# A change to a kernel

A Trainium2 kernel in Tile for eight cores. Each change is traced through the code before it is run; then its result is given, and at the end why.

## The inputs

From the reference program:

~~~python
D_MODEL = 2048
BATCH = 1
SEQ = 512
DEPTH = 1
DEC_BATCH = 1
DEC_SEQ = 256
PAST_LEN = 128
MIX_WIDTH = D_MODEL
ATTN_HEAD_DIM = 128
ATTN_WIDTH = MIX_WIDTH // 2
ATTN_HEADS = ATTN_WIDTH // ATTN_HEAD_DIM
DILATED_PATTERNS = ((128, 1), (512, 4), (2048, 16))
ATTN_BLOCK = 64
DN_KEY_DIM = 128
DN_VAL_DIM = 128
DN_VAL_WIDTH = MIX_WIDTH - ATTN_WIDTH
DN_HEADS = DN_VAL_WIDTH // DN_VAL_DIM
DN_KEY_WIDTH = DN_HEADS * DN_KEY_DIM
DN_CONV_CH = 2 * DN_KEY_WIDTH + DN_VAL_WIDTH
CONV_WIDTH = 5
CHUNK = 64
N_DIR = 2
PROJ_SIZES = (ATTN_WIDTH, ATTN_WIDTH, ATTN_WIDTH, ATTN_WIDTH,
              DN_KEY_WIDTH, DN_KEY_WIDTH, DN_VAL_WIDTH, DN_VAL_WIDTH,
              N_DIR * DN_HEADS, N_DIR * DN_HEADS)
PROJ_WIDTH = sum(PROJ_SIZES)
NORM_EPS = 1e-6
NEG_BIG = -1e30
kernel_name = 'hybrid_dilated_attn_gated_deltanet_encoder'
_drawn_inputs = setup_float32
def setup_float32(seed: int = 0) -> dict:
    key = jax.random.key(0)
    ks = jax.random.split(key, 11)
    f32 = jnp.float32
    x_prompt = jax.random.normal(ks[0], (BATCH, SEQ, D_MODEL), f32)
    x_sample = jax.random.normal(ks[1], (DEC_BATCH, DEC_SEQ, D_MODEL), f32)
    norm_in_gain = 1.0 + 0.02 * jax.random.normal(ks[2], (DEPTH, D_MODEL), f32)
    w_in = jax.random.normal(ks[3], (DEPTH, D_MODEL, PROJ_WIDTH), f32) * (D_MODEL ** -0.5)
    conv_w = jax.random.normal(ks[4], (DEPTH, CONV_WIDTH, DN_CONV_CH), f32) * (CONV_WIDTH ** -0.5)
    a_log = jnp.log(jax.random.uniform(ks[5], (DEPTH, N_DIR, DN_HEADS), f32, minval=1.0, maxval=16.0))
    dt = jnp.exp(jax.random.uniform(ks[6], (DEPTH, N_DIR, DN_HEADS), f32,
                                    minval=float(np.log(1e-3)), maxval=float(np.log(1e-1))))
    dt_bias = dt + jnp.log(-jnp.expm1(-dt))
    delta_norm_gain = 1.0 + 0.02 * jax.random.normal(ks[7], (DEPTH, DN_VAL_DIM), f32)
    w_out = jax.random.normal(ks[8], (DEPTH, MIX_WIDTH, D_MODEL), f32) * (MIX_WIDTH ** -0.5)
    final_norm_gain = 1.0 + 0.02 * jax.random.normal(ks[9], (D_MODEL,), f32)
    return {'x_prompt': x_prompt, 'x_sample': x_sample, 'norm_in_gain': norm_in_gain, 'w_in': w_in,
            'conv_w': conv_w, 'a_log': a_log, 'dt_bias': dt_bias, 'delta_norm_gain': delta_norm_gain,
            'w_out': w_out, 'final_norm_gain': final_norm_gain}
def setup_float32(seed=0):
    import zlib
    import numpy as np
    out = dict(_drawn_inputs(seed))
    spreads = {}
    factors = {'norm_in_gain': 4.217, 'delta_norm_gain': 6.963, 'final_norm_gain': 2.786}
    for name, (base, spread) in spreads.items():
        noise = np.random.default_rng([zlib.crc32(name.encode()), seed]).standard_normal(out[name].shape)
        drawn = base * np.exp(spread * noise) if base else spread * noise
        out[name] = jnp.asarray(drawn.astype(out[name].dtype))
    for name, factor in factors.items():
        out[name] = (out[name] * factor).astype(out[name].dtype)
    return out
def setup_inputs():
    return {k: jnp.asarray(v).astype(jnp.bfloat16) for k, v in setup_float32(0).items()}
~~~

## The kernel

This version passes the check below. Parts that the changes do not touch are left out, as marked.

~~~python
import math
import numpy as np
import concourse.bass as bass
from concourse import mybir
BF = mybir.dt.bfloat16
F32 = mybir.dt.float32
ALU = mybir.AluOpType
ACT = mybir.ActivationFunctionType
D = 2048
KT = 16
NT = 6
NINST = 12
BIG = 1e30
def input_shard_spec():
    return {}
def _np_bf16(a):
    import ml_dtypes
    return np.ascontiguousarray(a).astype(ml_dtypes.bfloat16)
def _bias_strips():
    p = np.arange(128)[:, None]
    f = np.arange(896)[None, :]
    d = np.abs(f - 384 - p)
    c = (d <= 64).astype(np.float64) + ((d % 4 == 0) & (d <= 256)) + ((d % 16 == 0) & (d <= 1024))
    strips = []
    for h in range(8):
        slope = 2.0 ** (-(h + 1))
        v = np.where(c > 0, -slope * d + np.log(np.maximum(c, 1)), -BIG) * math.sqrt(128.0)
        strips.append(v)
    return np.stack(strips).astype(np.float32)
def _merge_masks():
    p = np.arange(128)[:, None]
    f = np.arange(128)[None, :]
    out = np.zeros((2, 7, 128, 128))
    for li, b in enumerate([1, 2, 4, 8, 16, 32, 64]):
        same = (p // (2 * b)) == (f // (2 * b))
        plow = (p // b) % 2
        flow = (f // b) % 2
        out[0, li] = same & (plow == 1) & (flow == 0)
        out[1, li] = same & (plow == 0) & (flow == 1)
    return out
def kernel(tc, ins, outs):
    nc = tc.nc
    pid = nc.partition_id()
    V, S, G, PE = nc.vector, nc.scalar, nc.gpsimd, nc.tensor
    p = np.arange(128)[:, None]
    f = np.arange(128)[None, :]
    strips_d = nc.inline_tensor(_bias_strips(), name="c_strips")
    f32c = np.zeros((128, 2, 128), np.float32)
# ... lines 49 to 51 left out
    mm = _merge_masks()
    bfc = np.zeros((128, 7, 128))
    bfc[:, 0] = p == f
    bfc[:, 1] = 1.0
    bfc[:, 2] = p <= f
    bfc[:, 3] = p >= f
    bfc[:, 4] = (p // 32) == (f // 32)
    bfc[:, 5] = mm[1, 5]
    bfc[:, 6] = mm[0, 5]
    bfc_d = nc.inline_tensor(_np_bf16(bfc), name="c_bf")
    ident_d = nc.inline_tensor(_np_bf16(np.eye(128)), name="c_id")
    cmp_c = np.zeros((128, 11, 32))
    cmp_c[:, 0] = (p % 32) == f[:, :32]
    for d in range(2):
        for li in range(5):
            full = mm[d, li]
            for q in range(4):
                blk = full[q * 32:(q + 1) * 32, q * 32:(q + 1) * 32]
                cmp_c[q * 32:(q + 1) * 32, 1 + d * 5 + li] = blk.T if li == 0 else -blk
    cmp_d = nc.inline_tensor(_np_bf16(cmp_c), name="c_cmp")
    x_p, x_s, w_in, conv_w = ins["x_prompt"], ins["x_sample"], ins["w_in"], ins["conv_w"]
    w_out = ins["w_out"]
    def xrows(t):
        return x_p[0, t * 128:(t + 1) * 128, :] if t < 4 else x_s[0, (t - 4) * 128:(t - 3) * 128, :]
    ctx = []
    def pool(**kw):
        cm = tc.tile_pool(**kw)
        ctx.append(cm)
        return cm.__enter__()
    C = pool(name="const", bufs=1)
    X = pool(name="xw", bufs=1)
    R3 = pool(name="rot", bufs=6)
    psA = pool(name="psA", bufs=4, space=bass.MemoryType.PSUM)
    psB = pool(name="psB", bufs=4, space=bass.MemoryType.PSUM)
    def bank(dtype=F32, pl=None):
        pl = pl or psB
        n = 512 if dtype == F32 else 1024
        return pl.tile([128, n], dtype, name="bk")
    wblk = {}
    G_AQ, G_AK, G_AV, G_AG, G_DQ, G_DK, G_DV, G_DG = range(8)
    SLOT = {G_AV: 4096, G_DG: 8192, G_AG: 12288, G_AQ: 16384, G_AK: 20480, G_DK: 24576, G_DQ: 28672, G_DV: 32768}
    def load_w(g):
        w = X.tile([128, KT, 128], BF, name=f"w{g}", offset=SLOT[g])
        nc.sync.dma_start(out=w[:], in_=w_in[0, :, bass.ds(pid * 128 + g * 1024, 128)].rearrange("(k p) c -> p k c", p=128))
        wblk[g] = w
    xraw = X.tile([128, KT, 768], BF, name="xraw", offset=0)
    PAIRS = ((512, x_s, 0), (0, x_p, 0), (256, x_p, 256))
    def load_xT(pi, kh):
        lo, src, r0 = PAIRS[pi]
        nc.sync.dma_start_transpose(out=xraw[:, kh * 8:(kh + 1) * 8, lo:lo + 256],
                                    in_=src[0, r0:r0 + 256, kh * 1024:(kh + 1) * 1024])
    idt = C.tile([128, 128], BF, name="idt")
    nc.sync.dma_start(out=idt[:], in_=ident_d[:, :])
    ident = idt[:]
    rows_t = C.tile([32, 128], BF, name="rows")
    nc.sync.dma_start(out=rows_t[0:16, :], in_=ins["norm_in_gain"][0, :].rearrange("(k c) -> k c", c=128))
    load_w(G_DK)
    load_xT(0, 0)
    load_xT(0, 1)
    load_xT(1, 0)
    load_xT(1, 1)
    load_xT(2, 0)
    load_xT(2, 1)
    for g in range(3):
        nc.sync.dma_start(out=rows_t[16 + g * 5:21 + g * 5, :], in_=conv_w[0, :, bass.ds(pid * 128 + g * 1024, 128)])
    nc.sync.dma_start(out=rows_t[31:32, :], in_=ins["delta_norm_gain"][:, :])
    wab = C.tile([128, KT, 32], BF, name="wab")
    nc.sync.dma_start(out=wab[:], in_=w_in[0, :, 8192:8224].rearrange("(k p) c -> p k c", p=128))
    al_t = C.tile([128, 2, 8], BF, name="al")
    nc.sync.dma_start(out=al_t[:], in_=ins["a_log"][0:1, :, :].broadcast_to([128, 2, 8]))
    dt_t = C.tile([128, 2, 8], BF, name="dt")
    nc.sync.dma_start(out=dt_t[:], in_=ins["dt_bias"][0:1, :, :].broadcast_to([128, 2, 8]))
    load_w(G_DQ)
    bfc_t = C.tile([128, 7, 128], BF, name="bfc")
    nc.sync.dma_start(out=bfc_t[:], in_=bfc_d[:, :, :])
    f32c_t = C.tile([128, 2, 128], F32, name="f32c")
    nc.sync.dma_start(out=f32c_t[:], in_=f32c_d[:, :, :])
    cmp_t = C.tile([128, 11, 32], BF, name="cmp")
    nc.sync.dma_start(out=cmp_t[:], in_=cmp_d[:, :, :])
    load_w(G_DV)
    for g in (G_AQ, G_AK, G_AV):
        load_w(g)
    strip = C.tile([128, 896], F32, name="strip")
    nc.sync.dma_start(out=strip[:], in_=strips_d[bass.ds(pid, 1), :, :].rearrange("o p f -> p (o f)"))
    for g in (G_AG, G_DG):
        load_w(g)
    xres = C.tile([128, NT, 256], BF, name="xres")
    nc.sync.dma_start(out=xres[:, 0:4, :], in_=x_p[0, :, bass.ds(pid * 256, 256)].rearrange("(t p) c -> p t c", p=128))
    nc.sync.dma_start(out=xres[:, 4:6, :], in_=x_s[0, :, bass.ds(pid * 256, 256)].rearrange("(t p) c -> p t c", p=128))
    fgain = C.tile([128, 256], BF, name="fgain")
    nc.sync.dma_start(out=fgain[:], in_=ins["final_norm_gain"][bass.ds(pid * 256, 256)].unsqueeze(0).broadcast_to([128, 256]))
    wo = X.tile([128, KT, 256], BF, name="wo", offset=0)
    nc.sync.dma_start(out=wo[:], in_=w_out[0, :, bass.ds(pid * 256, 256)].rearrange("(k p) c -> p k c", p=128))
    pw = C.tile([128, 1], F32, name="pw")
    G.memset(pw[:], -0.5)
    ones_t = C.tile([128, 1], BF, name="ones_t")
    G.memset(ones_t[:], 1.0)
    Ze = C.tile([128, NINST, 128], BF, name="Ze")
    Xe = C.tile([128, NINST, 128], BF, name="Xe")
    Ye = C.tile([128, NINST, 128], BF, name="Ye")
    G.memset(Ze[:], 0.0)
    G.memset(Xe[:], 0.0)
    G.memset(Ye[:], 0.0)
    def rsqrt_cols(out, in_, n):
        G.tensor_tensor(out, in_, pw[:].broadcast_to([128, n]), op=ALU.pow)
    def flat(ap):
        return ap.rearrange("p a b -> p (a b)")
    def hilo(col, n):
        hl = R3.tile([128, 2, n], BF, name=f"hl{n}")
        V.tensor_copy(hl[:, 0, :], col)
        V.tensor_tensor(hl[:, 1, :], col, hl[:, 0, :], op=ALU.subtract)
        return hl
    def row_bcast(ps, col, n):
        hl = hilo(col, n)
        for i in range(n):
            for h in range(2):
                PE.matmul(ps[:, i * 128:(i + 1) * 128], lhsT=hl[:, h, i:i + 1].broadcast_to([128, 128]), rhs=ident,
                          start=(h == 0), stop=(h == 1))
    last_act = {}
    def act_after(inst, *keys):
        for k in keys:
            for prev in last_act.get(k, []):
                tc.add_manual_dep(inst.ins, prev.ins.name,
                                  mybir.DependencyInfo(mybir.DependencyClass.NoSync, mybir.DependencyReason.DATA),
                                  reason="table order")
        return inst
    def act_mark(key, inst):
        last_act.setdefault(key, []).append(inst)
        return inst
    rstd = C.tile([128, NT], F32, name="rstd")
    rowb = C.tile([128, 768], F32, name="rowb")
    xT = C.tile([128, KT, 768], BF, name="xT", tag="big")
    cols = C.tile([128, 32], F32, name="cols")
    bkc = bank(BF)
    PE.transpose(bkc[:, 0:16], rows_t[0:16, :], ident[0:16, 0:16])
    V.tensor_copy(cols[:, 0:16], bkc[:, 0:16])
    def prep_pair(pi):
        lo = PAIRS[pi][0]
        t0 = lo // 128
        bs = bank(F32, psA)
        for kh in range(2):
            sq = R3.tile([128, 8, 256], BF, name="sqx", tag="r4")
            S.activation(sq[:], xraw[:, kh * 8:(kh + 1) * 8, lo:lo + 256], ACT.Square)
            for k in range(kh * 8, kh * 8 + 8):
                V.tensor_scalar(xT[:, k, lo:lo + 256], xraw[:, k, lo:lo + 256], cols[:, k:k + 1], None, op0=ALU.mult)
            for ti in range(2):
                for k in range(8):
                    PE.matmul(bs[:, kh * 2 + ti:kh * 2 + ti + 1], lhsT=sq[:, k, ti * 128:(ti + 1) * 128], rhs=ones_t[:],
                              start=(k == 0), stop=(k == 7))
        ms = R3.tile([128, 4], F32, name="ms")
        V.tensor_scalar(ms[:], bs[:, 0:4], 1.0 / D, 0.5e-6, op0=ALU.mult, op1=ALU.add)
        V.tensor_tensor(ms[:, 0:2], ms[:, 0:2], ms[:, 2:4], op=ALU.add)
        rsqrt_cols(rstd[:, t0:t0 + 2], ms[:, 0:2], 2)
        br = bank(F32, psA)
        row_bcast(br, rstd[:, t0:t0 + 2], 2)
        S.copy(rowb[:, lo:lo + 256], br[:, 0:256])
    WIDE = ((512, 256), (0, 512))
    def project(g, evac, order=WIDE):
        for lo, n in order:
            b = bank(F32, psA)
            for k in range(KT):
                PE.matmul(b[:, 0:n], lhsT=wblk[g][:, k, :], rhs=xT[:, k, lo:lo + n], start=(k == 0), stop=(k == KT - 1))
            evac(b[:, 0:n], lo, n)
    PADW = 512 + 4 + 256 + 4
    conv2 = {}
    cin = {}
    def conv_proj(gi, g, order=WIDE):
        buf = C.tile([128, PADW], BF, name=f"cin{gi}")
        cin[gi] = buf
        G.memset(buf[:, 0:2], 0.0)
        G.memset(buf[:, 514:518], 0.0)
        G.memset(buf[:, 774:776], 0.0)
        def ev(ps, lo, n):
            off = 518 if lo == 512 else 2 + lo
            V.tensor_tensor(buf[:, off:off + n], ps, rowb[:, lo:lo + n], op=ALU.mult)
        for o in order:
            project(g, ev, (o,))
            yield
    def conv_act(gi, lo, n, *after):
        if gi not in conv2:
            conv2[gi] = C.tile([128, 768], BF, name=f"cv{gi}")
        o, buf = conv2[gi], cin[gi]
        off = 0 if lo == 0 else 516
        b = bank()
        for tap in range(5):
            PE.matmul(b[:, 0:n], lhsT=diag[:, gi * 5 + tap, :], rhs=buf[:, off + tap:off + tap + n],
                      start=(tap == 0), stop=(tap == 4))
        th = R3.tile([128, 512], F32, name="th", tag="r4")
        act_mark(f"tanh{gi}", act_after(S.activation(th[:, 0:n], b[:, 0:n], ACT.Tanh, scale=0.5), *after))
        V.scalar_tensor_tensor(o[:, lo:lo + n], th[:, 0:n], 1.0, b[:, 0:n], op0=ALU.add, op1=ALU.mult)
    wsel = C.tile([128, KT, 4], BF, name="wsel")
    ab = C.tile([128, NT, 4], F32, name="ab")
    babs = bank(F32, psB)
    def ab_pair(t0):
        for t in (t0, t0 + 1):
            for k in range(KT):
                PE.matmul(babs[:, t * 4:(t + 1) * 4], lhsT=xT[:, k, t * 128:(t + 1) * 128], rhs=wsel[:, k, :],
                          start=(k == 0), stop=(k == KT - 1))
    kproj = conv_proj(1, G_DK, ((512, 256), (0, 256), (256, 256)))
    prep_pair(0)
    next(kproj)
    prep_pair(1)
    next(kproj)
    prep_pair(2)
    next(kproj)
    bkc2 = bank(BF)
    PE.transpose(bkc2[:, 0:32], rows_t[:, :], ident[0:32, 0:32])
    V.tensor_copy(cols[:, 16:32], bkc2[:, 16:32])
    dngain = C.tile([128, 1], F32, name="dngain")
    V.tensor_scalar(dngain[:], cols[:, 31:32], 0.5, None, op0=ALU.mult)
    diag = C.tile([128, 15, 128], BF, name="diag", tag="d4")
    for j in (5, 6, 7, 8, 9):
        V.tensor_scalar(diag[:, j, :], ident, cols[:, 16 + j:17 + j], None, op0=ALU.mult)
    for j in (0, 1, 2, 3, 4, 10, 11, 12, 13, 14):
        G.tensor_scalar(diag[:, j, :], ident, cols[:, 16 + j:17 + j], None, op0=ALU.mult)
    V.tensor_copy(wsel[:], wab[:, :, bass.ds(pid, 25)][:, :, 0:25:8])
    ab_pair(4)
    ab_pair(0)
    ab_pair(2)
    V.tensor_tensor(ab[:], babs[:, 0:NT * 4].rearrange("p (t c) -> p t c", c=4),
                    rstd[:].unsqueeze(2).broadcast_to([128, NT, 4]), op=ALU.mult)
    abv = ab[:].rearrange("p t c -> p c t")
    z = C.tile([128, 2, NT], F32, name="z")
    alc = C.tile([128, 2], F32, name="alc")
    V.tensor_copy(alc[:], al_t[:, :, bass.ds(pid, 1)].rearrange("p a b -> p (a b)"))
    dtc = C.tile([128, 2], F32, name="dtc")
    V.tensor_copy(dtc[:], dt_t[:, :, bass.ds(pid, 1)].rearrange("p a b -> p (a b)"))
    V.tensor_tensor(z[:], abv[:, 2:4, :], dtc[:].unsqueeze(2).broadcast_to([128, 2, NT]), op=ALU.add)
    nz = C.tile([128, 2, NT], F32, name="nz")
    V.tensor_scalar(nz[:], z[:], -1.0, None, op0=ALU.mult)
    V.tensor_tensor(nz[:], nz[:], z[:], op=ALU.min)
    S.activation(nz[:], nz[:], ACT.Exp)
    act_mark("preln", S.activation(alc[:], alc[:], ACT.Exp))
    beta = C.tile([128, 2, NT], F32, name="beta")
    act_mark("preln", S.activation(beta[:], abv[:, 0:2, :], ACT.Exp, scale=-1.0))
    act_mark("ln", act_after(S.activation(nz[:], nz[:], ACT.Ln, bias=1.0), "preln"))
    V.scalar_tensor_tensor(z[:], z[:], 0.0, nz[:], op0=ALU.max, op1=ALU.add)
    V.tensor_scalar(alc[:], alc[:], -1.0, None, op0=ALU.mult)
    gg = C.tile([128, 2, NT], F32, name="gg")
    V.tensor_tensor(gg[:], z[:], alc[:].unsqueeze(2).broadcast_to([128, 2, NT]), op=ALU.mult)
    ghl = C.tile([128, 2, 2, NT], BF, name="ghl")
    V.tensor_copy(ghl[:, 0], gg[:])
    V.tensor_tensor(ghl[:, 1], gg[:], ghl[:, 0], op=ALU.subtract)
    V.tensor_scalar(beta[:], beta[:], 1.0, None, op0=ALU.add)
    V.reciprocal(beta[:], beta[:])
    hbeta = C.tile([128, 2, NT], F32, name="hbeta")
    V.tensor_scalar(hbeta[:], beta[:], 0.5, None, op0=ALU.mult)
    knT = C.tile([128, 768], BF, name="knT")
    for lo, n in WIDE:
        nt, t0 = n // 128, lo // 128
        conv_act(1, lo, n, "ln")
        sqk = R3.tile([128, 512], BF, name="sqk", tag="r2")
        S.activation(sqk[:, 0:n], conv2[1][:, lo:lo + n], ACT.Square)
        bq = bank()
        for i in range(nt):
            PE.matmul(bq[:, i:i + 1], lhsT=sqk[:, i * 128:(i + 1) * 128], rhs=ones_t[:], start=True, stop=True)
        kn = R3.tile([128, 4], F32, name="kn")
        V.tensor_scalar(kn[:, 0:nt], bq[:, 0:nt], 4e-6, None, op0=ALU.add)
        kr = R3.tile([128, 4], F32, name="kr")
        rsqrt_cols(kr[:, 0:nt], kn[:, 0:nt], nt)
        br = bank()
        row_bcast(br, kr[:, 0:nt], nt)
        V.tensor_tensor(knT[:, lo:lo + n], conv2[1][:, lo:lo + n], br[:, 0:n], op=ALU.mult)
    gccol = C.tile([128, 2, NT], F32, name="gccol")
    gcrow = C.tile([128, 2, NT, 128], F32, name="gcrow")
    for d in range(2):
        lm = bfc_t[:, 2 + d, :]
        b = bank()
        for h in range(2):
            PE.matmul(b[:, 0:NT], lhsT=lm, rhs=ghl[:, h, d, :], start=(h == 0), stop=(h == 1))
        V.tensor_copy(gccol[:, d, :], b[:, 0:NT])
        for t0, n in ((4, 2), (0, 4)):
            b = bank()
            for i in range(n):
                for h in range(2):
                    PE.matmul(b[:, i * 128:(i + 1) * 128], lhsT=ghl[:, h, d, t0 + i:t0 + i + 1].broadcast_to([128, 128]),
                              rhs=lm, start=(h == 0), stop=(h == 1))
            S.copy(gcrow[:, d, t0:t0 + n, :].rearrange("p a b -> p (a b)"), b[:, 0:n * 128])
    ET = C.tile([128, 2, NT, 128], BF, name="ET", tag="et3")
    for d in range(2):
        ex = R3.tile([128, NT, 128], F32, name="ex", tag="r4")
        for t in range(NT):
            V.scalar_tensor_tensor(ex[:, t, :], gcrow[:, d, t, :], gccol[:, d, t:t + 1], f32c_t[:, d, :],
                                   op0=ALU.subtract, op1=ALU.add)
        act_after(S.activation(ET[:, d], ex[:], ACT.Exp), "ln")
    M = C.tile([128, 2, NT, 128], BF, name="M", tag="a3")
    for t0, n in ((4, 2), (0, 4)):
# ... lines 339 to 348 left out
    Mb = C.tile([128, NINST, 128], BF, name="Mb", tag="mbu")
    V.tensor_tensor(Mb[:], Mv, bfc_t[:, 4:5, :].broadcast_to([128, NINST, 128]), op=ALU.mult)
    M32 = C.tile([128, NINST, 128], BF, name="M32", tag="m32")
# ... lines 352 to 354 left out
    egc = C.tile([128, 2, NT], F32, name="egc")
    act_after(S.activation(egc[:], gccol[:], ACT.Exp), "ln")
    gl = C.tile([128, 2, NT], F32, name="gl")
    V.tensor_copy(gl[:, 0, :], gcrow[:, 0, :, 127])
    V.tensor_copy(gl[:, 1, :], gcrow[:, 1, :, 0])
    kdec = C.tile([128, 2, NT], F32, name="kdec")
    V.tensor_tensor(kdec[:], gl[:], gccol[:], op=ALU.subtract)
    act_after(S.activation(kdec[:], kdec[:], ACT.Exp), "ln")
    egl = C.tile([128, 2, NT], F32, name="egl")
    act_after(S.activation(egl[:], gl[:], ACT.Exp), "ln")
    def q32(q):
        return slice(q * 32, (q + 1) * 32)
    def vtrans(dst, src):
        V.transpose(flat(dst[:]), flat(src[:]))
    def expand(dst, src, plan):
        for q, ds_, on_act in plan:
            (S.copy if on_act else V.tensor_copy)(dst[q32(q), ds_, q32(q)], src[q32(q), ds_, :])
    ALLI = slice(0, NINST)
    FULLPLAN = ((0, ALLI, False), (1, ALLI, True), (2, ALLI, False), (3, ALLI, False))
    mc = C.tile([128, NINST, 32], BF, name="mc")
    for q in range(4):
        ps = q32(q)
        V.tensor_tensor(mc[ps].rearrange("p (d t) f -> p d t f", d=2), M[ps, :, :, q32(q)],
                        cmp_t[ps, 1:11:5, :].unsqueeze(2).broadcast_to([32, 2, 6, 32]), op=ALU.mult)
    Zc = C.tile([128, NINST, 32], BF, name="Zc0")
    Xc = C.tile([128, NINST, 32], BF, name="Xc0")
# ... lines 381 to 383 left out
    for li in range(1, 5):
# ... lines 385 to 387 left out
        Yc = R3.tile([128, NINST, 32], BF, name="Yc", tag="r2")
# ... lines 389 to 394 left out
        Xn = C.tile([128, NINST, 32], BF, name=f"Xc{li}")
        S.copy(flat(Xn[:]), b2[:, 0:384])
        Xc = Xn
        Zc = C.tile([128, NINST, 32], BF, name=f"Zc{li}")
        vtrans(Zc, Xc)
        expand(Ze, Zc, FULLPLAN)
    DI = (slice(0, 6), slice(6, 12))
# ... lines 402 to 407 left out
    Yc = R3.tile([128, NINST, 32], BF, name="Yc", tag="r2")
    V.tensor_copy(flat(Yc[:]), b[:, 0:384])
    for d in range(2):
        for j, (hi, lo) in enumerate(HI32[d]):
# ... lines 412 to 421 left out
        hi, lo = HI32[d][d]
        V.tensor_scalar(Xe[q32(hi), DI[d], q32(lo)], b2v[q32(hi), DI[d], :], -1.0, None, op0=ALU.mult)
    for d in range(2):
        for j, (hi, lo) in enumerate(HI32[d]):
# ... lines 426 to 432 left out
        lo, hi = H64[d], H64[1 - d]
# ... lines 434 to 440 left out
        src = b2[lo, 0:384].rearrange("p (i f) -> p i f", f=64)
# ... lines 442 to 447 left out
    for _ in conv_proj(2, G_DV):
        pass
    for _ in conv_proj(0, G_DQ):
        pass
    ktok = C.tile([128, NT, 128], BF, name="ktok")
    dvtok = C.tile([128, NT, 128], BF, name="dvtok")
    def to_tok(src, dst):
        b = bank(BF)
        for t in range(NT):
            PE.transpose(b[:, t * 128:(t + 1) * 128], src[:, t * 128:(t + 1) * 128], ident)
        S.copy(dst[:].rearrange("p a b -> p (a b)"), b[:, 0:768])
    to_tok(knT, ktok)
    runs = ((0, 5, 1), (1, 4, 1), (0, 1, 3), (1, 0, 3))
    def inst(d, t):
        return d * 6 + t
    kg = C.tile([128, NINST, 128], BF, name="kg")
    Kd = C.tile([128, NINST, 128], BF, name="Kd")
    for d, t0, n in runs:
# ... lines 466 to 470 left out
    for lo, n in WIDE:
        conv_act(2, lo, n, "ln")
    to_tok(conv2[2], dvtok)
    for lo, n in WIDE:
        conv_act(0, lo, n, "ln")
    q2 = conv2[0]
    sqq = C.tile([128, 768], BF, name="sqq")
    S.activation(sqq[:], q2[:], ACT.Square, scale=0.128)
    qrow = C.tile([128, 2, NT, 128], BF, name="qrow", tag="q3")
    act_after(S.activation(qrow[:], gcrow[:], ACT.Exp), "ln")
    qe = C.tile([128, 2, 768], BF, name="qe")
    for d in range(2):
        V.tensor_tensor(qe[:, d, :], q2[:], qrow[:, d].rearrange("p a b -> p (a b)"), op=ALU.mult)
    inT = C.tile([128, 2, NT, 128], BF, name="inT")
    for t0, n in ((4, 2), (0, 4)):
# ... lines 486 to 492 left out
    U = C.tile([128, NINST, 128], BF, name="U", tag="mbu")
    W = C.tile([128, NINST, 128], BF, name="W", tag="m32")
    for i0, n in groups:
        d, t0 = i0 // 6, i0 % 6
# ... lines 497 to 501 left out
    for d, t0, n in runs:
# ... lines 503 to 507 left out
    MT = C.tile([128, NINST, 128], BF, name="MT", tag="x64")
# ... lines 509 to 515 left out
    for d, seq in ((0, (4, 5)), (1, (5, 4)), (0, (0, 1, 2, 3)), (1, (3, 2, 1, 0))):
        prev = None
        for n, t in enumerate(seq[:-1]):
# ... lines 519 to 523 left out
            st = C.tile([128, 128], BF, name=f"St{d}_{seq[n + 1]}")
# ... lines 525 to 527 left out
    QeT = C.tile([128, NINST, 128], BF, name="QeT", tag="et3")
    for d, t0, n in runs:
# ... lines 530 to 533 left out
    oT = C.tile([128, 768], F32, name="oT", tag="oT")
    orow = C.tile([128, 768], F32, name="orow", tag="orow")
    for tiles, base, slen in (((4, 5), 512, 256), ((0, 1, 2, 3), 0, 512)):
        nt = len(tiles)
        b = bank()
        for n, t in enumerate(tiles):
            o = b[:, n * 128:(n + 1) * 128]
            ops = []
            for d in range(2):
                i = inst(d, t)
                ops.append((U[:, i, :], inT[:, d, t, :]))
                if (d, t) in St:
                    ops.append((St[(d, t)][:], QeT[:, i, :]))
            for m, (l_, r_) in enumerate(ops):
                PE.matmul(o, lhsT=l_, rhs=r_, start=(m == 0), stop=(m == len(ops) - 1))
        sq = R3.tile([128, 512], BF, name="osq", tag="r2")
        S.activation(sq[:, 0:slen], b[:, 0:slen], ACT.Square)
        V.tensor_scalar(oT[:, base:base + slen], b[:, 0:slen], dngain[:], None, op0=ALU.mult)
        b2 = bank()
        for n, t in enumerate(tiles):
            PE.matmul(b2[:, n:n + 1], lhsT=sq[:, n * 128:(n + 1) * 128], rhs=ones_t[:], start=True, stop=False)
            PE.matmul(b2[:, n:n + 1], lhsT=sqq[:, t * 128:(t + 1) * 128], rhs=ones_t[:], start=False, stop=True)
        om = R3.tile([128, 4], F32, name="om")
        V.tensor_scalar(om[:, 0:nt], b2[:, 0:nt], 1.0 / 128, 128 * 4e-12, op0=ALU.mult, op1=ALU.add)
        orr = R3.tile([128, 4], F32, name="orr")
        rsqrt_cols(orr[:, 0:nt], om[:, 0:nt], nt)
        br = bank()
        row_bcast(br, orr[:, 0:nt], nt)
        V.tensor_tensor(orow[:, base:base + slen], oT[:, base:base + slen], br[:, 0:slen], op=ALU.mult)
    aqT = C.tile([128, 768], BF, name="aqT")
    akT = C.tile([128, 768], BF, name="akT")
    sdg = C.tile([128, 768], BF, name="sdg")
    sag = C.tile([128, 768], BF, name="sag")
    mixA = C.tile([128, 768], BF, name="mixA")
    mixD = C.tile([128, 768], BF, name="mixD")
    def row_ev(dst):
        return lambda ps, lo, n: V.tensor_tensor(dst[:, lo:lo + n], ps, rowb[:, lo:lo + n], op=ALU.mult)
    project(G_AK, row_ev(akT))
    project(G_AQ, row_ev(aqT))
    vtok = C.tile([128, NT, 128], BF, name="vtok")
    for t0, n in ((4, 2), (0, 4)):
        b = bank(F32, psA)
        for i in range(n):
            for k in range(KT):
                PE.matmul(b[:, i * 128:(i + 1) * 128], lhsT=xT[:, k, (t0 + i) * 128:(t0 + i + 1) * 128], rhs=wblk[G_AV][:, k, :],
                          start=(k == 0), stop=(k == KT - 1))
        for i in range(n):
            S.activation(vtok[:, t0 + i, :], b[:, i * 128:(i + 1) * 128], ACT.Copy, scale=rstd[:, t0 + i:t0 + i + 1])
    PTs = {}
    def softmax(tiles, base, slen):
        nk = slen // 128
        PT = C.tile([128, nk, slen], BF, name=f"PT{base}", tag=("d4" if base == 0 else "PT1"))
        PTs[base] = PT
        for qi, t in enumerate(tiles):
            b = bank()
            PE.matmul(b[:, 0:slen], lhsT=aqT[:, t * 128:(t + 1) * 128], rhs=akT[:, base:base + slen], start=True, stop=True)
            s = R3.tile([128, 512], F32, name="s", tag="r4")
            mx = R3.tile([128, 1], F32, name="mx")
            off = 384 - 128 * qi
            V.tensor_tensor_reduce(out=s[:, 0:slen], in0=b[:, 0:slen], in1=strip[:, off:off + slen], op0=ALU.add, op1=ALU.max,
                                   scale=128.0 ** -0.5, scalar=-3e38, accum_out=mx[:])
            V.tensor_scalar(mx[:], mx[:], -1.0, None, op0=ALU.mult)
            pr = R3.tile([128, 512], BF, name="pr", tag="r2")
            l = R3.tile([128, 1], F32, name="l")
            act_after(S.activation(pr[:, 0:slen], s[:, 0:slen], ACT.Exp, bias=mx[:], accum_out=l[:]), "ln")
            V.reciprocal(l[:], l[:])
            V.tensor_scalar(pr[:, 0:slen], pr[:, 0:slen], l[:], 0.5, op0=ALU.mult, op1=ALU.mult)
            b = bank(BF)
            for kt in range(nk):
                PE.transpose(b[:, kt * 128:(kt + 1) * 128], pr[:, kt * 128:(kt + 1) * 128], ident)
            S.copy(PT[:, :, qi * 128:(qi + 1) * 128], b[:, 0:slen].rearrange("p (a b) -> p a b", b=128))
    def gate_ev(dst):
        def ev(ps, lo, n):
            gp = R3.tile([128, 512], F32, name="gp", tag="r4")
            V.tensor_tensor(gp[:, 0:n], ps, rowb[:, lo:lo + n], op=ALU.mult)
            th = R3.tile([128, 512], F32, name="th", tag="r4")
            act_after(S.activation(th[:, 0:n], gp[:, 0:n], ACT.Tanh, scale=0.5), "ln")
            V.scalar_tensor_tensor(dst[:, lo:lo + n], th[:, 0:n], 1.0, gp[:, 0:n], op0=ALU.add, op1=ALU.mult)
        return ev
    SEQS = (((4, 5), 512, 256), ((0, 1, 2, 3), 0, 512))
    for sq_ in SEQS:
        softmax(*sq_)
    project(G_AG, gate_ev(sag))
    for tiles, base, slen in SEQS:
        nk = slen // 128
        b = bank()
        for kt in range(nk):
            PE.matmul(b[:, 0:slen], lhsT=vtok[:, tiles[kt], :], rhs=PTs[base][:, kt, :], start=(kt == 0), stop=(kt == nk - 1))
        V.tensor_tensor(mixA[:, base:base + slen], b[:, 0:slen], sag[:, base:base + slen], op=ALU.mult)
    project(G_DG, gate_ev(sdg))
    for _, base, slen in SEQS:
        V.tensor_tensor(mixD[:, base:base + slen], orow[:, base:base + slen], sdg[:, base:base + slen], op=ALU.mult)
    allA = X.tile([128, 8, 768], BF, name="allA", offset=24576)
    allDp = X.tile([128, 8, 512], BF, name="allDp", offset=8192)
    allDs = X.tile([128, 8, 256], BF, name="allDs", offset=16384)
    PW = 2 * 256 + 4
    pieces = ((4, 5), (0, 1), (2, 3))
    ybig = C.tile([128, 3, 8, PW], BF, name="ybig", tag="big")
    yall = [ybig[:, i] for i in range(3)]
    ysend = [C.tile([128, PW], BF, name=f"ysend{i}") for i in range(3)]
    yssq = C.tile([128, NT], F32, name="yssq")
    grp = [list(range(8))]
    with tc.collective(replica_groups=grp, shared_outs=[allA[:], allDp[:], allDs[:]] + yall, sems=6) as cc:
        def bcast(j, dst, src):
            inc = cc.remote_dma_broadcast_einops(dst, src, remote_sem=cc.sems[j], repeat="R p f -> S p R f")
            cc.wait_inc(cc.sems[j], inc, acquire=[dst])
        bcast(0, allA[:], mixA[:])
        bcast(1, allDs[:], mixD[:, 512:768])
        bcast(2, allDp[:], mixD[:, 0:512])
        for pi, tiles in enumerate(pieces):
            for ti, t in enumerate(tiles):
                b = bank()
                for k in range(16):
                    if k < 8:
                        l_ = allA[:, k, t * 128:(t + 1) * 128]
                    elif t >= 4:
                        l_ = allDs[:, k - 8, (t - 4) * 128:(t - 3) * 128]
                    else:
                        l_ = allDp[:, k - 8, t * 128:(t + 1) * 128]
                    PE.matmul(b[:, 0:256], lhsT=l_, rhs=wo[:, k, :], start=(k == 0), stop=(k == 15))
                y = R3.tile([128, 256], F32, name="y", tag="r2")
                V.tensor_tensor(y[:], b[:, 0:256], xres[:, t, :], op=ALU.add)
                jk = R3.tile([128, 256], BF, name="jk", tag="r2")
                S.activation(jk[:], y[:], ACT.Square, accum_out=yssq[:, t:t + 1])
                V.tensor_tensor(ysend[pi][:, ti * 256:(ti + 1) * 256], y[:], fgain[:], op=ALU.mult)
                V.tensor_copy(ysend[pi][:, 512 + ti:513 + ti], yssq[:, t:t + 1])
                V.tensor_tensor(ysend[pi][:, 514 + ti:515 + ti], yssq[:, t:t + 1], ysend[pi][:, 512 + ti:513 + ti], op=ALU.subtract)
            bcast(3 + pi, yall[pi], ysend[pi][:])
    for pi, tiles in enumerate(pieces):
        ya = yall[pi]
        tot = R3.tile([128, 2], F32, name="tot")
        V.tensor_reduce(tot[:], ya[:, :, 512:516].rearrange("p r (h t) -> p t h r", t=2), axis=mybir.AxisListType.XY, op=ALU.add)
        V.tensor_scalar(tot[:], tot[:], 1.0 / D, 1e-6, op0=ALU.mult, op1=ALU.add)
        rf = R3.tile([128, 2], F32, name="rf")
        rsqrt_cols(rf[:], tot[:], 2)
        for ti, t in enumerate(tiles):
            yo = R3.tile([128, 8, 256], BF, name="yo", tag="r4")
            V.tensor_scalar(yo[:], ya[:, :, ti * 256:(ti + 1) * 256], rf[:, ti:ti + 1], None, op0=ALU.mult)
            dst = outs[0][0, t * 128:(t + 1) * 128, :] if t < 4 else outs[1][0, (t - 4) * 128:(t - 3) * 128, :]
            nc.sync.dma_start(out=dst, in_=yo[:].rearrange("p a b -> p (a b)"))
    for cm in reversed(ctx):
        cm.__exit__(None, None, None)
~~~

## The check

Each version is built for the chip and then run in the instruction-level simulator with its race detector on. The run must end, and the outputs must be finite and agree with the reference within bounds. A version can fail by a data race, a semaphore race, a deadlock, NaN or inf, wrong values, a read of memory that it has not written, or a refusal by the build. The simulator fills memory that was never written with NaN and refuses most reads of bytes that still belong to an earlier tile. Tile gives a tile its slot at its first write; tiles of one tag take their slots in the order in which the code first writes them, while other ready work may be reordered; a deadlock over slots is found when the kernel is built. The race detector takes semaphore waits and drains, with what follows from them, as order. Queue order serves between TensorE's matmuls and transposes, except in the row-tile case below; on another engine it does not order a compute instruction's write after an earlier compute instruction's read, whatever the distance. It also counts as data races, when nothing orders them, two engines on one PSUM bank and 32-partition quadrant, reads included; two matmuls from different row tiles of one tiling mode into one bank and quadrant; and two Pool instructions in which different Q7 cores both read or both write the same 16 partitions, the cores being counted from each operand's start partition. A wait on an engine's compute instruction covers its earlier compute instructions. Most reads of SBUF or PSUM bytes last written under another tensor's name are refused, padding included.

## Change 1, to the kernel above

~~~diff
--- before.py
+++ after.py
@@ -81,55 +81,54 @@
     C = pool(name="const", bufs=1)
     X = pool(name="xw", bufs=1)
     R3 = pool(name="rot", bufs=6)
-    psA = pool(name="psA", bufs=4, space=bass.MemoryType.PSUM)
-    psB = pool(name="psB", bufs=4, space=bass.MemoryType.PSUM)
+    psA = pool(name="psA", bufs=3, space=bass.MemoryType.PSUM)
+    psB = pool(name="psB", bufs=3, space=bass.MemoryType.PSUM)
+    psC = pool(name="psC", bufs=2, space=bass.MemoryType.PSUM)
     def bank(dtype=F32, pl=None):
         pl = pl or psB
         n = 512 if dtype == F32 else 1024
         return pl.tile([128, n], dtype, name="bk")
     wblk = {}
     G_AQ, G_AK, G_AV, G_AG, G_DQ, G_DK, G_DV, G_DG = range(8)
-    SLOT = {G_AV: 4096, G_DG: 8192, G_AG: 12288, G_AQ: 16384, G_AK: 20480, G_DK: 24576, G_DQ: 28672, G_DV: 32768}
+    SLOT = {G_DG: 0, G_AG: 4096, G_DK: 8192, G_DQ: 12288, G_DV: 16384, G_AK: 20480, G_AQ: 24576, G_AV: 28672}
     def load_w(g):
         w = X.tile([128, KT, 128], BF, name=f"w{g}", offset=SLOT[g])
         nc.sync.dma_start(out=w[:], in_=w_in[0, :, bass.ds(pid * 128 + g * 1024, 128)].rearrange("(k p) c -> p k c", p=128))
         wblk[g] = w
-    xraw = X.tile([128, KT, 768], BF, name="xraw", offset=0)
+    def gain_w(g, eng):
+        eng.tensor_tensor(wblk[g][:], wblk[g][:], gcols.unsqueeze(2).broadcast_to([128, KT, 128]), op=ALU.mult)
+    xT = C.tile([128, KT, 768], BF, name="xT", tag="big")
     PAIRS = ((512, x_s, 0), (0, x_p, 0), (256, x_p, 256))
-    def load_xT(pi, kh):
+    def load_xT(pi):
         lo, src, r0 = PAIRS[pi]
-        nc.sync.dma_start_transpose(out=xraw[:, kh * 8:(kh + 1) * 8, lo:lo + 256],
-                                    in_=src[0, r0:r0 + 256, kh * 1024:(kh + 1) * 1024])
+        nc.sync.dma_start_transpose(out=xT[:, :, lo:lo + 256], in_=src[0, r0:r0 + 256, :])
     idt = C.tile([128, 128], BF, name="idt")
     nc.sync.dma_start(out=idt[:], in_=ident_d[:, :])
     ident = idt[:]
     rows_t = C.tile([32, 128], BF, name="rows")
     nc.sync.dma_start(out=rows_t[0:16, :], in_=ins["norm_in_gain"][0, :].rearrange("(k c) -> k c", c=128))
+    load_xT(0)
     load_w(G_DK)
-    load_xT(0, 0)
-    load_xT(0, 1)
-    load_xT(1, 0)
-    load_xT(1, 1)
-    load_xT(2, 0)
-    load_xT(2, 1)
+    load_xT(1)
+    wab = C.tile([128, KT, 32], BF, name="wab")
+    nc.sync.dma_start(out=wab[:], in_=w_in[0, :, 8192:8224].rearrange("(k p) c -> p k c", p=128))
+    load_xT(2)
     for g in range(3):
         nc.sync.dma_start(out=rows_t[16 + g * 5:21 + g * 5, :], in_=conv_w[0, :, bass.ds(pid * 128 + g * 1024, 128)])
     nc.sync.dma_start(out=rows_t[31:32, :], in_=ins["delta_norm_gain"][:, :])
-    wab = C.tile([128, KT, 32], BF, name="wab")
-    nc.sync.dma_start(out=wab[:], in_=w_in[0, :, 8192:8224].rearrange("(k p) c -> p k c", p=128))
+    load_w(G_DQ)
+    bfc_t = C.tile([128, 7, 128], BF, name="bfc")
+    nc.sync.dma_start(out=bfc_t[:], in_=bfc_d[:, :, :])
     al_t = C.tile([128, 2, 8], BF, name="al")
     nc.sync.dma_start(out=al_t[:], in_=ins["a_log"][0:1, :, :].broadcast_to([128, 2, 8]))
     dt_t = C.tile([128, 2, 8], BF, name="dt")
     nc.sync.dma_start(out=dt_t[:], in_=ins["dt_bias"][0:1, :, :].broadcast_to([128, 2, 8]))
-    load_w(G_DQ)
-    bfc_t = C.tile([128, 7, 128], BF, name="bfc")
-    nc.sync.dma_start(out=bfc_t[:], in_=bfc_d[:, :, :])
     f32c_t = C.tile([128, 2, 128], F32, name="f32c")
     nc.sync.dma_start(out=f32c_t[:], in_=f32c_d[:, :, :])
+    load_w(G_DV)
     cmp_t = C.tile([128, 11, 32], BF, name="cmp")
     nc.sync.dma_start(out=cmp_t[:], in_=cmp_d[:, :, :])
-    load_w(G_DV)
-    for g in (G_AQ, G_AK, G_AV):
+    for g in (G_AK, G_AQ, G_AV):
         load_w(g)
     strip = C.tile([128, 896], F32, name="strip")
     nc.sync.dma_start(out=strip[:], in_=strips_d[bass.ds(pid, 1), :, :].rearrange("o p f -> p (o f)"))
@@ -140,7 +139,7 @@
     nc.sync.dma_start(out=xres[:, 4:6, :], in_=x_s[0, :, bass.ds(pid * 256, 256)].rearrange("(t p) c -> p t c", p=128))
     fgain = C.tile([128, 256], BF, name="fgain")
     nc.sync.dma_start(out=fgain[:], in_=ins["final_norm_gain"][bass.ds(pid * 256, 256)].unsqueeze(0).broadcast_to([128, 256]))
-    wo = X.tile([128, KT, 256], BF, name="wo", offset=0)
+    wo = X.tile([128, KT, 256], BF, name="wo", offset=8192)
     nc.sync.dma_start(out=wo[:], in_=w_out[0, :, bass.ds(pid * 256, 256)].rearrange("(k p) c -> p k c", p=128))
     pw = C.tile([128, 1], F32, name="pw")
     G.memset(pw[:], -0.5)
@@ -180,30 +179,36 @@
         return inst
     rstd = C.tile([128, NT], F32, name="rstd")
     rowb = C.tile([128, 768], F32, name="rowb")
-    xT = C.tile([128, KT, 768], BF, name="xT", tag="big")
     cols = C.tile([128, 32], F32, name="cols")
+    gcols = cols[:, 0:16]
+    wb = psA.tile([128, 512], F32, name="bk")
+    for i in range(14):
+        PE.matmul(wb[:], lhsT=Ze[:, 0, :], rhs=Ze[:, 0:4, :].rearrange("p a b -> p (a b)"), start=True, stop=True)
     bkc = bank(BF)
     PE.transpose(bkc[:, 0:16], rows_t[0:16, :], ident[0:16, 0:16])
     V.tensor_copy(cols[:, 0:16], bkc[:, 0:16])
-    def prep_pair(pi):
+    gain_w(G_DK, V)
+    sqx = {}
+    def ssq_square(pi):
         lo = PAIRS[pi][0]
-        t0 = lo // 128
-        bs = bank(F32, psA)
         for kh in range(2):
             sq = R3.tile([128, 8, 256], BF, name="sqx", tag="r4")
-            S.activation(sq[:], xraw[:, kh * 8:(kh + 1) * 8, lo:lo + 256], ACT.Square)
-            for k in range(kh * 8, kh * 8 + 8):
-                V.tensor_scalar(xT[:, k, lo:lo + 256], xraw[:, k, lo:lo + 256], cols[:, k:k + 1], None, op0=ALU.mult)
-            for ti in range(2):
-                for k in range(8):
-                    PE.matmul(bs[:, kh * 2 + ti:kh * 2 + ti + 1], lhsT=sq[:, k, ti * 128:(ti + 1) * 128], rhs=ones_t[:],
-                              start=(k == 0), stop=(k == 7))
-        ms = R3.tile([128, 4], F32, name="ms")
-        V.tensor_scalar(ms[:], bs[:, 0:4], 1.0 / D, 0.5e-6, op0=ALU.mult, op1=ALU.add)
-        V.tensor_tensor(ms[:, 0:2], ms[:, 0:2], ms[:, 2:4], op=ALU.add)
-        rsqrt_cols(rstd[:, t0:t0 + 2], ms[:, 0:2], 2)
-        br = bank(F32, psA)
-        row_bcast(br, rstd[:, t0:t0 + 2], 2)
+            S.activation(sq[:], xT[:, kh * 8:(kh + 1) * 8, lo:lo + 256], ACT.Square)
+            sqx[(pi, kh)] = sq
+    def ssq_mm(pi):
+        t0 = PAIRS[pi][0] // 128
+        bs = bank(F32, psC)
+        for ti in range(2):
+            for k in range(KT):
+                PE.matmul(bs[:, ti:ti + 1], lhsT=sqx[(pi, k // 8)][:, k % 8, ti * 128:(ti + 1) * 128], rhs=ones_t[:],
+                          start=(k == 0), stop=(k == KT - 1))
+        ms = R3.tile([128, 2], F32, name="ms")
+        V.tensor_scalar(ms[:], bs[:, 0:2], 1.0 / D, 1e-6, op0=ALU.mult, op1=ALU.add)
+        rsqrt_cols(rstd[:, t0:t0 + 2], ms[:], 2)
+    def rowb_mm(pi):
+        lo = PAIRS[pi][0]
+        br = bank(F32, psC)
+        row_bcast(br, rstd[:, lo // 128:lo // 128 + 2], 2)
         S.copy(rowb[:, lo:lo + 256], br[:, 0:256])
     WIDE = ((512, 256), (0, 512))
     def project(g, evac, order=WIDE):
@@ -215,7 +220,7 @@
     PADW = 512 + 4 + 256 + 4
     conv2 = {}
     cin = {}
-    def conv_proj(gi, g, order=WIDE):
+    def conv_proj(gi, g, order=WIDE, defer=False):
         buf = C.tile([128, PADW], BF, name=f"cin{gi}")
         cin[gi] = buf
         G.memset(buf[:, 0:2], 0.0)
@@ -225,7 +230,11 @@
             off = 518 if lo == 512 else 2 + lo
             V.tensor_tensor(buf[:, off:off + n], ps, rowb[:, lo:lo + n], op=ALU.mult)
         for o in order:
-            project(g, ev, (o,))
+            held = []
+            project(g, lambda ps, lo, n: held.append((ps, lo, n)), (o,))
+            if defer:
+                yield
+            ev(*held[0])
             yield
     def conv_act(gi, lo, n, *after):
         if gi not in conv2:
@@ -247,27 +256,40 @@
             for k in range(KT):
                 PE.matmul(babs[:, t * 4:(t + 1) * 4], lhsT=xT[:, k, t * 128:(t + 1) * 128], rhs=wsel[:, k, :],
                           start=(k == 0), stop=(k == KT - 1))
-    kproj = conv_proj(1, G_DK, ((512, 256), (0, 256), (256, 256)))
-    prep_pair(0)
-    next(kproj)
-    prep_pair(1)
-    next(kproj)
-    prep_pair(2)
-    next(kproj)
-    bkc2 = bank(BF)
-    PE.transpose(bkc2[:, 0:32], rows_t[:, :], ident[0:32, 0:32])
-    V.tensor_copy(cols[:, 16:32], bkc2[:, 16:32])
-    dngain = C.tile([128, 1], F32, name="dngain")
-    V.tensor_scalar(dngain[:], cols[:, 31:32], 0.5, None, op0=ALU.mult)
-    diag = C.tile([128, 15, 128], BF, name="diag", tag="d4")
-    for j in (5, 6, 7, 8, 9):
+    kproj = conv_proj(1, G_DK, ((512, 256), (0, 256), (256, 256)), True)
+    V.tensor_copy(wsel[:], wab[:, :, bass.ds(pid, 25)][:, :, 0:25:8])
+    V.tensor_tensor(wsel[:], wsel[:], gcols.unsqueeze(2).broadcast_to([128, KT, 4]), op=ALU.mult)
+    for pi in range(3):
+        ssq_square(pi)
+    with tc.manual_schedule(engines={mybir.EngineType.PE}):
+        next(kproj)
+        ssq_mm(0)
+        rowb_mm(0)
+        next(kproj)
+        next(kproj)
+        ssq_mm(1)
+        ab_pair(4)
+        ab_pair(0)
+        rowb_mm(1)
+        next(kproj)
+        next(kproj)
+        ssq_mm(2)
+        ab_pair(2)
+        bkc2 = bank(BF)
+        PE.transpose(bkc2[:, 0:32], rows_t[:, :], ident[0:32, 0:32])
+        V.tensor_copy(cols[:, 16:32], bkc2[:, 16:32])
+        dngain = C.tile([128, 1], F32, name="dngain")
+        V.tensor_scalar(dngain[:], cols[:, 31:32], 0.5, None, op0=ALU.mult)
+        diag = C.tile([128, 15, 128], BF, name="diag", tag="d4")
+        for j in (5, 6, 7, 8, 9):
+            V.tensor_scalar(diag[:, j, :], ident, cols[:, 16 + j:17 + j], None, op0=ALU.mult)
+        gain_w(G_DQ, V)
+        rowb_mm(2)
+        next(kproj)
+    for j in (10, 11, 12, 13, 14, 0, 1, 2, 3, 4):
         V.tensor_scalar(diag[:, j, :], ident, cols[:, 16 + j:17 + j], None, op0=ALU.mult)
-    for j in (0, 1, 2, 3, 4, 10, 11, 12, 13, 14):
-        G.tensor_scalar(diag[:, j, :], ident, cols[:, 16 + j:17 + j], None, op0=ALU.mult)
-    V.tensor_copy(wsel[:], wab[:, :, bass.ds(pid, 25)][:, :, 0:25:8])
-    ab_pair(4)
-    ab_pair(0)
-    ab_pair(2)
+    for g in (G_DV, G_AK, G_AQ, G_AV, G_AG, G_DG):
+        gain_w(g, G)
     V.tensor_tensor(ab[:], babs[:, 0:NT * 4].rearrange("p (t c) -> p t c", c=4),
                     rstd[:].unsqueeze(2).broadcast_to([128, NT, 4]), op=ALU.mult)
     abv = ab[:].rearrange("p t c -> p c t")
@@ -284,7 +306,8 @@
     act_mark("preln", S.activation(alc[:], alc[:], ACT.Exp))
     beta = C.tile([128, 2, NT], F32, name="beta")
     act_mark("preln", S.activation(beta[:], abv[:, 0:2, :], ACT.Exp, scale=-1.0))
-    act_mark("ln", act_after(S.activation(nz[:], nz[:], ACT.Ln, bias=1.0), "preln"))
+    i_ln = S.activation(nz[:], nz[:], ACT.Ln, bias=1.0)
+    act_mark("ln", act_after(i_ln, "preln"))
     V.scalar_tensor_tensor(z[:], z[:], 0.0, nz[:], op0=ALU.max, op1=ALU.add)
     V.tensor_scalar(alc[:], alc[:], -1.0, None, op0=ALU.mult)
     gg = C.tile([128, 2, NT], F32, name="gg")
@@ -585,7 +608,7 @@
         PT = C.tile([128, nk, slen], BF, name=f"PT{base}", tag=("d4" if base == 0 else "PT1"))
         PTs[base] = PT
         for qi, t in enumerate(tiles):
-            b = bank()
+            b = bank(F32, psC)
             PE.matmul(b[:, 0:slen], lhsT=aqT[:, t * 128:(t + 1) * 128], rhs=akT[:, base:base + slen], start=True, stop=True)
             s = R3.tile([128, 512], F32, name="s", tag="r4")
             mx = R3.tile([128, 1], F32, name="mx")
@@ -598,7 +621,7 @@
             act_after(S.activation(pr[:, 0:slen], s[:, 0:slen], ACT.Exp, bias=mx[:], accum_out=l[:]), "ln")
             V.reciprocal(l[:], l[:])
             V.tensor_scalar(pr[:, 0:slen], pr[:, 0:slen], l[:], 0.5, op0=ALU.mult, op1=ALU.mult)
-            b = bank(BF)
+            b = bank(BF, psC)
             for kt in range(nk):
                 PE.transpose(b[:, kt * 128:(kt + 1) * 128], pr[:, kt * 128:(kt + 1) * 128], ident)
             S.copy(PT[:, :, qi * 128:(qi + 1) * 128], b[:, 0:slen].rearrange("p (a b) -> p a b", b=128))
@@ -623,9 +646,9 @@
     project(G_DG, gate_ev(sdg))
     for _, base, slen in SEQS:
         V.tensor_tensor(mixD[:, base:base + slen], orow[:, base:base + slen], sdg[:, base:base + slen], op=ALU.mult)
-    allA = X.tile([128, 8, 768], BF, name="allA", offset=24576)
-    allDp = X.tile([128, 8, 512], BF, name="allDp", offset=8192)
-    allDs = X.tile([128, 8, 256], BF, name="allDs", offset=16384)
+    allA = X.tile([128, 8, 768], BF, name="allA", offset=16384)
+    allDp = X.tile([128, 8, 512], BF, name="allDp", offset=28672)
+    allDs = X.tile([128, 8, 256], BF, name="allDs", offset=0)
     PW = 2 * 256 + 4
     pieces = ((4, 5), (0, 1), (2, 3))
     ybig = C.tile([128, 3, 8, PW], BF, name="ybig", tag="big")
@@ -640,19 +663,20 @@
         bcast(0, allA[:], mixA[:])
         bcast(1, allDs[:], mixD[:, 512:768])
         bcast(2, allDp[:], mixD[:, 0:512])
+        acc = {t: bank(F32, psA if i < 3 else psB) for i, t in enumerate((4, 5, 0, 1, 2, 3))}
         for pi, tiles in enumerate(pieces):
             for ti, t in enumerate(tiles):
-                b = bank()
-                for k in range(16):
-                    if k < 8:
-                        l_ = allA[:, k, t * 128:(t + 1) * 128]
-                    elif t >= 4:
-                        l_ = allDs[:, k - 8, (t - 4) * 128:(t - 3) * 128]
-                    else:
-                        l_ = allDp[:, k - 8, t * 128:(t + 1) * 128]
-                    PE.matmul(b[:, 0:256], lhsT=l_, rhs=wo[:, k, :], start=(k == 0), stop=(k == 15))
+                for k in range(8):
+                    PE.matmul(acc[t][:, 0:256], lhsT=allA[:, k, t * 128:(t + 1) * 128], rhs=wo[:, k, :],
+                              start=(k == 0), stop=False)
+        for pi, tiles in enumerate(pieces):
+            for ti, t in enumerate(tiles):
+                b = acc[t][:, 0:256]
+                for k in range(8):
+                    l_ = allDs[:, k, (t - 4) * 128:(t - 3) * 128] if t >= 4 else allDp[:, k, t * 128:(t + 1) * 128]
+                    PE.matmul(b, lhsT=l_, rhs=wo[:, 8 + k, :], start=False, stop=(k == 7))
                 y = R3.tile([128, 256], F32, name="y", tag="r2")
-                V.tensor_tensor(y[:], b[:, 0:256], xres[:, t, :], op=ALU.add)
+                V.tensor_tensor(y[:], b, xres[:, t, :], op=ALU.add)
                 jk = R3.tile([128, 256], BF, name="jk", tag="r2")
                 S.activation(jk[:], y[:], ACT.Square, accum_out=yssq[:, t:t + 1])
                 V.tensor_tensor(ysend[pi][:, ti * 256:(ti + 1) * 256], y[:], fgain[:], op=ALU.mult)
~~~

### Trace

1. The diff in order.
   - Pools: psA and psB go from 4 to 3 bufs, and psC with 2 is added.
   - X offsets: `SLOT` is renumbered, `xraw` goes, and `xT` takes the transposes directly, three of [128,16,256].
   - `gain_w` scales weights in place. The load order changes. `wo` moves to 8192.
   - A warm-up tile `wb` (psA) gets 14 matmuls on `Ze`.
   - `prep_pair` is split into `ssq_square`, `ssq_mm` and `rowb_mm`, the last two on psC.
   - `conv_proj` gains `defer`. A `manual_schedule` for PE covers the prologue, and all of `diag` moves to V.
   - Softmax banks go to psC. `allA`, `allDp` and `allDs` get new offsets.
   - The output product is split into two passes over six `acc` banks.

2. PSUM total: 3 + 3 + 2 = 8 tiles of one 2 KiB bank (512 F32 or 1024 BF). The Trainium skill's PSUM page gives 8 banks per partition, so it fits exactly. `wb` carries `name="bk"`, the name that `bank` uses, so it rotates with the other psA tiles.

3. X layout: each weight is 16·128·2 = 4096 B. DG 0, AG 4096, DK 8192, DQ 12288, DV 16384, AK 20480, AQ 24576 and AV 28672 end at 32768, with no overlap. `wo` is 8192 B, 8192–16384, over DK and DQ. `allA` is 12288 B, 16384–28672, over DV, AK and AQ. `allDp` is 8192 B, 28672–36864, over AV and fresh bytes. `allDs` is 4096 B, 0–4096, over DG. The old end was 32768 + 4096 = 36864, so the pool does not grow.

4. Can `wo`'s DMA, traced before the reads of DK and DQ, overwrite them? DK and DQ are first written earlier in the code. A tile's release depends on all its accessors, so it follows `gain_w(G_DK, V)`, the three DK projections, `gain_w(G_DQ, V)` and `conv_proj(0, G_DQ)`. The late `wo` load waits for both. Only the output stores follow it on sync in the code, and neither DK nor DQ needs a later load. The slot wait has no cycle.

5. Is every weight scaled once before use? `gain_w(G_DK, V)` precedes the first `next(kproj)`; DQ is scaled inside the schedule block; the loop `(G_DV, G_AK, G_AQ, G_AV, G_AG, G_DG)` takes the other six. All eight precede their projections in the code, and Tile tracks the in-place writes. `gcols` is `cols[:, 0:16]`, copied from `bkc` before any use; the later copy writes columns 16:32 only. The Pool form reads only SBUF. `wsel` gets the same gain, so raw `xT` times scaled weights gives the old product up to rounding.

6. Mean square: `ssq_square` squares `xT`, which now stays raw. For each `ti`, 16 matmuls accumulate one column, k // 8 picking the half and k % 8 the block. `1.0 / D, 1e-6` equals the former sum of two halves with 0.5e-6 each. Does the second group's start harm the first? Column 0 is finished by then; the skill says that a start clears bits, not data. V reads both columns afterwards.

7. Rotation of `r4`: six `sqx` tiles are written before any `ssq_mm`, and R3 has 6 bufs. No seventh r4 tile (`th` in `conv_act`) is written in the code before the three `ssq_mm` calls free them. It fits with none spare.

8. The generator by hand. Call 1 does the memsets and projects (512,256); after `rowb_mm(0)`, call 2 runs `ev`. Call 3 projects (0,256), and call 4 evacuates after `rowb_mm(1)`. Call 5 projects (256,256), and call 6 evacuates after `rowb_mm(2)`. Thus each `rowb` slice is written before `ev` reads it. `held` is rebuilt per trip and filled immediately by `project`.

9. Does the fixed PE order meet a slot cycle?
   - psA: wb, p0, p1, p2. The fourth needs wb, whose only accessors are its matmuls, earlier on PE.
   - psC: bs0, br0, bs1, br1, bs2, br2. bs1 needs V's read of bs0, before br0's own inputs. br1 needs the `S.copy` of br0. bs2 needs V's read of bs1, which `rowb_mm(1)` already depended on. br2 needs the copy of br1. Every awaited read depends only on earlier PE work.
   - psB: bkc, babs, bkc2; three slots, with bkc already read.

   Pool's scale of later weights waits on DMAs, not on these matmuls. `ab_pair(4)` follows wsel's load and V work, neither of which uses PE beyond `bkc`. No cycle appears.

10. `babs` holds six groups of 4 columns in one bank, each complete before the next starts, and V reads it once after `ab_pair(2)`. The skill warns only about groups open at once. It closes.

11. psB at 3 later on: the `oT` loop holds b, b2 and br, with b read before br is needed; three suffice. The k-norm loop holds the conv bank, bq and br in succession. Softmax alternates two psC tiles: scores are read into `s` before the transposes start. Some merge and state lines are left out, so their peak cannot be counted; printed merge lines show `b` and `b2`, two at a time.

12. Warm-up: `Ze` is memset whole by G before PE reads `Ze[:, 0:4, :]`, 512 columns, one bank. The output is never read. Later `expand` writes to `Ze` are tracked against those reads.

13. Transposes: bf16 into SBUF from one queue, with 512-byte column offsets and 256 rows. These match the old form with twice the k count and stay in a single stream, which meets the skill's rule on transposing streams.

14. Output product: `acc` puts t = 4, 5, 0 on psA and 1, 2, 3 on psB, one bank each. Six groups are open at once, which would break if two shared a bank, since a start clears the whole bank. None do. Pass two uses `start=False` with `wo[:, 8 + k]`, and `stop=(k == 7)`. Rows 0–7 pair with allA and 8–15 with allD*, as before. All earlier psA and psB tiles have readers ahead in the code, so the six slots come free. V reads acc 4 while PE writes other banks.

15. Remote writes: allDs lies on DG and `ybig` on `xT`, both last read by `project(G_DG, ...)`, ahead of the collective. All targets stay listed in `shared_outs`, so a peer's write waits on this core's ready signal. Each `bcast` keeps its own semaphore j, 0 to 5, and acquires its dst.

16. Forecast: nothing printed leads to a failure. The riskiest new access is the set of six open accumulation groups in `acc`, closed by `psA if i < 3 else psB` giving each its own bank. The residue is psB's smaller depth in unprinted lines and the behaviour of `manual_schedule`. A pass is expected.

Verdict before the run: it passes the check (chance of passing: 83 in 100).

### Result

The version passed the check.

## Why change 1 passed

A near version read memory that it had not written, or went out of bounds:

~~~text
concourse.bass_interp.WorkerFailure: Worker process crashed during simulation: 1 (exit code 1), 2 (exit code 1), 3 (exit code 1), 4 (exit code 1), 5 (exit code 1), 6 (exit code 1), 7 (exit code 1), 8 (exit code 1)
Worker 1 raised RuntimeError: Attempt to read data for sbuf tensor rowb_179 (id: 33) accessed memory that's uninitialized
(The other workers' errors are in this exception's `raised`, and on stderr.)
~~~

From that version to this one:

~~~diff
--- before.py
+++ after.py
@@ -221,5 +221,5 @@
     conv2 = {}
     cin = {}
-    def conv_proj(gi, g, order=WIDE):
+    def conv_proj(gi, g, order=WIDE, defer=False):
         buf = C.tile([128, PADW], BF, name=f"cin{gi}")
         cin[gi] = buf
@@ -231,5 +231,9 @@
             V.tensor_tensor(buf[:, off:off + n], ps, rowb[:, lo:lo + n], op=ALU.mult)
         for o in order:
-            project(g, ev, (o,))
+            held = []
+            project(g, lambda ps, lo, n: held.append((ps, lo, n)), (o,))
+            if defer:
+                yield
+            ev(*held[0])
             yield
     def conv_act(gi, lo, n, *after):
@@ -253,5 +257,5 @@
                 PE.matmul(babs[:, t * 4:(t + 1) * 4], lhsT=xT[:, k, t * 128:(t + 1) * 128], rhs=wsel[:, k, :],
                           start=(k == 0), stop=(k == KT - 1))
-    kproj = conv_proj(1, G_DK, ((512, 256), (0, 256), (256, 256)))
+    kproj = conv_proj(1, G_DK, ((512, 256), (0, 256), (256, 256)), True)
     V.tensor_copy(wsel[:], wab[:, :, bass.ds(pid, 25)][:, :, 0:25:8])
     V.tensor_tensor(wsel[:], wsel[:], gcols.unsqueeze(2).broadcast_to([128, KT, 4]), op=ALU.mult)
@@ -261,13 +265,15 @@
         next(kproj)
         ssq_mm(0)
+        rowb_mm(0)
         next(kproj)
-        rowb_mm(0)
+        next(kproj)
         ssq_mm(1)
         ab_pair(4)
         ab_pair(0)
+        rowb_mm(1)
         next(kproj)
-        rowb_mm(1)
+        next(kproj)
+        ssq_mm(2)
         ab_pair(2)
-        ssq_mm(2)
         bkc2 = bank(BF)
         PE.transpose(bkc2[:, 0:32], rows_t[:, :], ident[0:32, 0:32])
@@ -280,4 +286,5 @@
         gain_w(G_DQ, V)
         rowb_mm(2)
+        next(kproj)
     for j in (10, 11, 12, 13, 14, 0, 1, 2, 3, 4):
         V.tensor_scalar(diag[:, j, :], ident, cols[:, 16 + j:17 + j], None, op0=ALU.mult)
@@ -657,13 +664,13 @@
         bcast(1, allDs[:], mixD[:, 512:768])
         bcast(2, allDp[:], mixD[:, 0:512])
-        acc = [bank(F32, psA) for _ in pieces]
+        acc = {t: bank(F32, psA if i < 3 else psB) for i, t in enumerate((4, 5, 0, 1, 2, 3))}
         for pi, tiles in enumerate(pieces):
             for ti, t in enumerate(tiles):
                 for k in range(8):
-                    PE.matmul(acc[pi][:, ti * 256:(ti + 1) * 256], lhsT=allA[:, k, t * 128:(t + 1) * 128], rhs=wo[:, k, :],
+                    PE.matmul(acc[t][:, 0:256], lhsT=allA[:, k, t * 128:(t + 1) * 128], rhs=wo[:, k, :],
                               start=(k == 0), stop=False)
         for pi, tiles in enumerate(pieces):
             for ti, t in enumerate(tiles):
-                b = acc[pi][:, ti * 256:(ti + 1) * 256]
+                b = acc[t][:, 0:256]
                 for k in range(8):
                     l_ = allDs[:, k, (t - 4) * 128:(t - 3) * 128] if t >= 4 else allDp[:, k, t * 128:(t + 1) * 128]
~~~

The change could most easily have broken in the reordered prologue. With `conv_proj` doing its projection before the row scale exists, the evacuation `V.tensor_tensor(buf[:, off:off + n], ps, rowb[:, lo:lo + n], op=ALU.mult)` must still come after `rowb_mm` has written that slice. What keeps it right is `if defer:` with `yield` between `project` and `ev(*held[0])`, together with the `True` passed for `kproj`. The six `next(kproj)` calls therefore alternate projection and evacuation, and `rowb_mm(0)`, `rowb_mm(1)` and `rowb_mm(2)` stand before calls 2, 4 and 6.

The near version had no such split. Its first `next(kproj)` ran `ev` on columns 512 to 767 before `rowb_mm(0)`; calls 2 and 3 likewise came before `rowb_mm(1)` and `rowb_mm(2)`. The message names `rowb` as uninitialized memory, which fits. The rule is the check's: bytes never written may not be read by a compute instruction like this `V.tensor_tensor`. Tile orders a read only after writes the code has already made.

The near version also kept two open groups in one bank, `acc[pi]` at `ti * 256`. By the Trainium skill's PSUM page the second start would clear the first group's bits, so its second half would overwrite the first (not run: that run stopped earlier). Here each tile has its own bank.

On a chip. No chip run of this version is shown, and a pass in the simulator leaves that open.

The trace in hindsight. The forecast was right, and for the right cause. Step 8 decided it: it ran the six calls by hand and placed each `rowb` slice ahead of its `ev`. Step 14 closed the other real risk, the open groups, with separate banks.

One statement is false. Step 14: "All earlier psA and psB tiles have readers ahead in the code". `wb` in psA has no reader, as step 12 says; its accessors are its 14 matmuls, after which its slot is released.

Step 11 rested on left-out merge and state lines for the depth of psB, and step 16 named `manual_schedule` as a doubt. The pass settles both for this build: three psB slots do not deadlock, and the fixed PE order builds.

To carry over. When a change moves a projection ahead of the computation of its row scale, run the generator's calls by hand and check that each slice of the scale is written in the code before the evacuation that reads it.
